# A change to a kernel

A Trainium2 kernel in Tile for eight cores. Each change is traced through the code before it is run; then its result is given, and at the end why.

## The inputs

From the reference program:

~~~python
D_MODEL = 1024
BATCH = 1
SEQ = 256
DEPTH = 2
GRID_W = 64
CTX_LEN = 256
NA_HEADS = 8
NA_HEAD_DIM = 64
NA_WIDTH = NA_HEADS * NA_HEAD_DIM
NA_KR_MAX = 8
NA_KC = 16
SC_WIDTH = D_MODEL - NA_WIDTH
SC_CONV_W = 3
IN_WIDTH = 3 * NA_WIDTH + 3 * SC_WIDTH
CONF_CONV_W = 31
N_EXPERTS = 16
N_GROUPS = 4
EXPERTS_PER_GROUP = N_EXPERTS // N_GROUPS
TOP_K = 2
EXPERT_FF = 512
N_EVEN = (DEPTH + 1) // 2
N_ODD = DEPTH // 2
EPS = 1e-6
kernel_name = "hybrid_natten_shortconv_conformer_grouped_moe_dit"
SPLITS = [NA_WIDTH, 2 * NA_WIDTH, 3 * NA_WIDTH, 3 * NA_WIDTH + SC_WIDTH, 3 * NA_WIDTH + 2 * SC_WIDTH]
_drawn_inputs = setup_float32
def setup_float32(seed: int = 0) -> dict:
    key = jax.random.key(0)
    ks = iter(jax.random.split(key, 32))
    nrm = lambda shape, s: jax.random.normal(next(ks), shape, jnp.float32) * s
    d = D_MODEL
    return {
        "x": nrm((BATCH, SEQ, d), 1.0),
        "c": nrm((BATCH, d), 1.0),
        "ctx": nrm((BATCH, CTX_LEN, d), 1.0),
        "c_ctx": nrm((d,), 1.0),
        "norm1_g": 1.0 + nrm((DEPTH, d), 0.02),
        "norm2_g": 1.0 + nrm((DEPTH, d), 0.02),
        "w_mod": nrm((DEPTH, d, 6 * d), 0.5 * d ** -0.5),
        "b_mod": nrm((DEPTH, 6 * d), 0.02),
        "na_w_in": nrm((N_EVEN, d, IN_WIDTH), d ** -0.5),
        "na_rpb": nrm((N_EVEN, NA_HEADS, 2 * NA_KR_MAX - 1, 2 * NA_KC - 1), 0.02),
        "sc_conv_w": nrm((N_EVEN, SC_CONV_W, SC_WIDTH), SC_CONV_W ** -0.5),
        "ab_w_out": nrm((N_EVEN, d, d), d ** -0.5),
        "cf_pw1_w": nrm((N_ODD, d, 2 * d), d ** -0.5),
        "cf_pw1_b": nrm((N_ODD, 2 * d), 0.02),
        "cf_dw_w": nrm((N_ODD, CONF_CONV_W, d), CONF_CONV_W ** -0.5),
        "cf_dw_b": nrm((N_ODD, d), 0.02),
        "cf_ln_g": 1.0 + nrm((N_ODD, d), 0.02),
        "cf_ln_b": nrm((N_ODD, d), 0.02),
        "cf_pw2_w": nrm((N_ODD, d, d), d ** -0.5),
        "cf_pw2_b": nrm((N_ODD, d), 0.02),
        "router_w": nrm((d, N_EXPERTS), d ** -0.5),
        "router_b": nrm((N_EXPERTS,), 0.01),
        "moe_w1": nrm((DEPTH, N_EXPERTS, d, EXPERT_FF), d ** -0.5),
        "moe_w3": nrm((DEPTH, N_EXPERTS, d, EXPERT_FF), d ** -0.5),
        "moe_w2": nrm((DEPTH, N_EXPERTS, EXPERT_FF, d), EXPERT_FF ** -0.5),
        "final_g": 1.0 + nrm((d,), 0.02),
    }
def setup_float32(seed=0):
    import zlib
    import numpy as np
    out = dict(_drawn_inputs(seed))
    spreads = {}
    factors = {'na_rpb': 64.0,
     'cf_pw1_b': 5.407,
     'cf_ln_g': 16.992,
     'cf_ln_b': 7.218,
     'cf_pw2_b': 13.894,
     'final_g': 8.093}
    for name, (base, spread) in spreads.items():
        noise = np.random.default_rng([zlib.crc32(name.encode()), seed]).standard_normal(out[name].shape)
        drawn = base * np.exp(spread * noise) if base else spread * noise
        out[name] = __import__('jax').numpy.asarray(drawn.astype(out[name].dtype))
    for name, factor in factors.items():
        out[name] = (out[name] * factor).astype(out[name].dtype)
    return out
def setup_inputs():
    return {k: jnp.asarray(v).astype(jnp.bfloat16) for k, v in setup_float32(0).items()}
~~~

## The kernel

This version passes the check below. Parts that the changes do not touch are left out, as marked.

~~~python
import numpy as np
import ml_dtypes
import concourse.bass as bass
from concourse import mybir
from concourse.expressions import smax, smin
BF = mybir.dt.bfloat16
F32 = mybir.dt.float32
I32 = mybir.dt.int32
ALU = mybir.AluOpType
AF = mybir.ActivationFunctionType
AX = mybir.AxisListType
RG = [list(range(8))]
EPS = 1e-6
D = 1024
CAP = 128
def input_shard_spec():
    a = ("core_a", "core_b", "hbm")
    return {
        "na_rpb": (None, a, None, None),
        "sc_conv_w": (None, None, a),
        "ab_w_out": (None, None, a),
        "cf_dw_w": (None, None, a),
        "cf_dw_b": (None, a),
        "cf_pw2_w": (None, None, a),
        "cf_pw2_b": (None, a),
    }
def host_consts():
    ident = np.eye(128, dtype=np.float32)
# ... lines 29 to 38 left out
    v01 = np.tile(valid, (2, 4))
    vneg = (v01 - 1.0) * 30000.0
    upper = upper + 1024.0 * ident
    iota = np.tile(np.arange(128, dtype=np.float32), (128, 1))
    bf = np.concatenate([ident, flip, upper, ones, v01, vneg, iota], axis=1)
    return bf.astype(ml_dtypes.bfloat16)
def kernel(tc, ins, outs):
    nc = tc.nc
    V, S, G, T, SP = nc.vector, nc.scalar, nc.gpsimd, nc.tensor, nc.sync
    pid = nc.partition_id()
    cbf_d = nc.inline_tensor(host_consts(), name="kconst_bf")
    with tc.sbuf_pool(name="sb", bufs=1) as p, tc.psum_pool(name="pa", bufs=4) as pa, \
            tc.psum_pool(name="pb", bufs=2) as pb, tc.psum_pool(name="pss", bufs=2) as pss:
        def bank(pool, tag, dt=F32):
            return pool.tile([128, 512 if dt == F32 else 1024], dt, name=tag + ("f" if dt == F32 else "h"), tag=tag)
        def A4(dt=F32):
            return bank(pa, "a", dt)
        def B2(dt=F32):
            return bank(pb, "b", dt)
        def SM(dt=F32):
            return bank(pss, "s", dt)
        shared = {"abR": "R1", "pay4R": "R1", "pay8R": "R1", "sq": "sq", "sq4": "sq", "sq5": "sq", "sq8": "sq",
                  "pay5R": "payR", "tg": "PT", "gcs": "rbc", "us": "sgm", "early_a": "w1_1", "early_b": "w3_1", "early_c": "w2_1"}
        def sb(shape, dt, name):
            base = name[2:] if name[:2] in ("M0", "M1", "O0", "O1") and name[2:] != "x1" else name
            return p.tile(shape, dt, name=name, tag=shared.get(base, base))
        def wait_for(dma, inst):
            tc.add_manual_dep(dma.ins, inst.ins.name, mybir.DependencyInfo(mybir.DependencyClass.Sync, mybir.DependencyReason.DATA), reason="load window")
# ... lines 67 to 71 left out
        win = eb[:, 4096:7168].rearrange("p (k s c) -> p k s c", k=8, s=6)
        hT = ec[:, 0:4096].rearrange("p (k t) -> p k t", k=8)
        wmA = ec[:, 4096:6144].rearrange("p (k n) -> p k n", k=8)
        braw = ec[:, 6144:6656].rearrange("p (a b) -> p a b", a=2)
        bmask = ec[:, 6656:7168].rearrange("p (a b) -> p a b", a=2)
        prob = ec[:, 7168:8192].rearrange("p (a b) -> p a b", a=2)
        zer = sb([128, 512], BF, "zer")
# ... lines 79 to 81 left out
        S.dma_start(out=kb[:, 0:128], in_=cbf_d[:, 0:128])
        S.dma_start(out=ct[0:8, :], in_=ins["c"].rearrange("a (k d) -> (a k) d", d=128))
        S.dma_start(out=ct[8:16, :], in_=ins["c_ctx"].rearrange("(k d) -> k d", d=128))
# ... lines 85 to 88 left out
        S.dma_start(out=pr1[0:16, :], in_=ins["norm1_g"].rearrange("l (k d) -> (l k) d", d=128))
        S.dma_start(out=pr1[16:32, :], in_=ins["norm2_g"].rearrange("l (k d) -> (l k) d", d=128))
        S.dma_start(out=pr1[32:128, :], in_=ins["b_mod"].rearrange("l (k d) -> (l k) d", d=128))
        pr3 = sb([64, 128], BF, "pr3")
        V.memset(pr3[:], 0.0)
        wout = sb([128, 8, 128], BF, "wout")
        rw = sb([128, 8, 16], BF, "rw")
        rwo = sb([128, 16], BF, "rwo")
        rbr = sb([1, 16], BF, "rbr")
        dw = ins["cf_dw_w"][0]
        small = [(pr3[60:63, 64:128], ins["sc_conv_w"][0]), (pr3[28:44, 0:64], dw[0:31:2, 0:64]), (pr3[28:43, 64:128], dw[1:31:2, 0:64]),
                 (pr3[44:59, 0:64], dw[1:31:2, 64:128]), (pr3[44:60, 64:128], dw[0:31:2, 64:128]),
                 (pr3[0:8, :], ins["cf_ln_g"].rearrange("a (k d) -> (a k) d", d=128)), (pr3[8:16, :], ins["cf_ln_b"].rearrange("a (k d) -> (a k) d", d=128)),
                 (pr3[16:24, :], ins["final_g"].rearrange("(k d) -> k d", d=128)), (pr3[24:25, :], ins["cf_pw1_b"][0:1, bass.ds(pid * 128, 128)]),
                 (pr3[25:26, :], ins["cf_pw1_b"][0:1, bass.ds(pid * 128 + 1024, 128)]), (pr3[26:27, :], ins["cf_dw_b"][0:1, :]), (pr3[27:28, :], ins["cf_pw2_b"][0:1, :])]
        small += [(rwo[:], ins["router_w"][bass.ds(pid * 128, 128), :]), (rbr[:], ins["router_b"].rearrange("(a e) -> a e", a=1))]
        for o, i_ in small[0:6]:
# ... lines 106 to 116 left out
        def load_projections(gate):
            for s in (0, 1, 2, 4, 5, 3):
                d = SP.dma_start(out=win[:, :, s, :], in_=ins["na_w_in"][0].rearrange("(k p) n -> p k n", p=128)[:, :, bass.ds(s * 512 + pid * 64, 64)])
                wait_for(d, gate)
            SP.dma_start(out=kb[:, 128:1152], in_=cbf_d[:, 128:1152])
            rp = ins["na_rpb"][0, 0, 0, 0:1]
            for t in range(2):
                for rr in range(2):
                    r = 2 * t + rr
                    ap = bass.AP(tensor=rp.tensor, offset=(7 - r) * 31 - 48, ap=[[1, 64], [31, 4], [1, 64]])
                    SP.dma_start(out=braw[rr * 64:rr * 64 + 64, t, :].rearrange("p (a b) -> p a b", a=4), in_=ap)
            wmb = ins["w_mod"][0].rearrange("(k p) n -> p k n", p=128)
            big = [(wmB[:, h * 4:h * 4 + 4], wmb[:, h * 4:h * 4 + 4, bass.ds(pid * 512 + 2048, 512)]) for h in range(2)]
# ... lines 130 to 134 left out
        def weight(nm, l):
            if (nm, l) not in moe_w:
                moe_w[nm, l] = sb([128, 2, 4, 1024] if nm == "w2" else [128, 2, 8, 512], BF, f"{nm}_{l}")
            return moe_w[nm, l]
# ... lines 139 to 141 left out
        def ex(name, l, e):
            t = ins[name][l]
            return t[bass.ds(pid + 8 * e, 1)].rearrange("a r n -> (a r) n").rearrange("(k p) n -> p k n", p=128)
        def up_chunk(l, e, hf, j):
            sn = ("w1", "w3")[j]
            nm = "moe_" + sn
            return lambda: SP.dma_start(out=weight(sn, l)[:, e, :, hf * 256:hf * 256 + 256], in_=ex(nm, l, e)[:, :, hf * 256:hf * 256 + 256])
        def dn_chunk(l, e, n):
            return lambda: SP.dma_start(out=weight("w2", l)[:, e, :, n * 512:n * 512 + 512], in_=ex("moe_w2", l, e)[:, :, n * 512:n * 512 + 512])
        def moe_chunks(l):
            return [up_chunk(l, e, hf, j) for e in range(2) for hf in range(2) for j in range(2)] + [dn_chunk(l, e, n) for e in range(2) for n in range(2)]
# ... lines 153 to 160 left out
        def window(i, inst):
            for f in plan[i]:
                d = f()
                if inst is not None:
                    wait_for(d, inst)
        ident = kb[:, 0:128]
        flip = kb[:, 128:256]
        upper = kb[:, 256:384]
        onesb = kb[:, 384:512]
        v01 = kb[:, 512:768]
        vneg = kb[:, 768:1024]
        iota = iota2 = kb[:, 1024:1152]
        kf = sb([128, 128], F32, "kf")
        V.tensor_copy(kf[:], ident)
        identf = kf[:]
        id2 = sb([128, 64], BF, "id2")
        V.tensor_tensor(id2[:], ident[:, 0:64], ident[:, 64:128], op=ALU.add)
        epst = sb([128, 1], F32, "epst")
        V.memset(epst[:], EPS)
        def exchange(pairs, pattern, mode, stream=None):
            with tc.collective(replica_groups=RG, shared_outs=[d for d, _ in pairs], sems=len(pairs), stream=stream) as cc:
                incs = [cc.remote_dma_broadcast_einops(d, s_, remote_sem=sem, **{mode: pattern}) for (d, s_), sem in zip(pairs, cc.sems)]
                for (d, _), sem, inc in zip(pairs, cc.sems, incs):
                    cc.wait_inc(sem, inc, acquire=[d])
        def allgather(*pairs, stream=None):
            exchange(pairs, "R p f -> S p R f", "repeat", stream)
        def alltoall(*pairs):
            exchange(pairs, "R p S f -> S p R f", "rearrange")
        gates, hooks = {}, {}
        def follow(inst, prev):
            tc.add_manual_dep(inst.ins, prev.ins.name, mybir.DependencyInfo(mybir.DependencyClass.NoSync, mybir.DependencyReason.SCHED_ONLY), reason="issue order")
            return inst
        def table(name, after):
            follow(S.preload_act_table_set(name), after)
        LNEXP, SILU = "natural_log_exp_and_others", "silu_and_others"
        def rstd_of(ss, n, name, scale=1.0 / D):
            ln = sb([128, n], F32, name + "_ln")
            S.activation(ln[:], ss, AF.Ln, bias=epst[:], scale=scale)
            rs = sb([128, n], F32, name + "_rs")
            hooks["exp"] = S.activation(rs[:], ln[:], AF.Exp, scale=-0.5)
            return rs
        def warm(n, prev, dst, cols=512):
            for _ in range(n):
                m = T.matmul(dst[:, 0:cols], zer[:, 0:128], zer[:, 0:cols], start=True, stop=True)
                if prev is not None:
                    follow(m, prev)
            return m
        wt = A4()
        warm(7, None, wt)
        ctp = SM(BF)
        ctt = T.transpose(ctp[:, 0:16], ct[:], ident[0:16, 0:16])
        cte = sb([128, 16], F32, "cte")
        hooks["cte"] = S.activation(cte[:], ctp[:, 0:16], AF.Exp, scale=-1.0)
        V.tensor_scalar(cte[:], cte[:], 1e30, 1.0, op0=ALU.min, op1=ALU.add)
        V.reciprocal(cte[:], cte[:])
        sT = sb([128, 8, 2], BF, "sT")
        hooks["sT"] = V.tensor_tensor(sT[:].rearrange("p k v -> p v k"), ctp[:, 0:16].rearrange("p (v k) -> p v k", v=2), cte[:].rearrange("p (v k) -> p v k", v=2), op=ALU.mult)
        def modmm(w, nb, v, name, c0=0, stream=None, prev=None, prevc=None):
            ps = SM()
            for b in range(nb):
                for k in range(8):
                    mm = T.matmul(ps[:, b * v:b * v + v], w[:, k, c0 + b * 128:c0 + b * 128 + 128], sT[:, k, 0:v], start=(k == 0), stop=(k == 7))
                    if prev is not None:
                        follow(mm, prev)
            hooks["gemv"] = mm
            loc = sb([128, nb * v], F32, name + "_l")
            gates[name] = V.tensor_copy(loc[:], ps[:, 0:nb * v])
            if prevc is not None:
                follow(gates[name], prevc)
            al = sb([128, 8, nb * v], F32, name + "_a")
            allgather((al[:], loc[:]), stream=stream)
# ... lines 232 to 237 left out
        window(0, None)
        qkx, qkc = B2(), B2()
        prp = SM(BF)
        lprp = follow(T.transpose(prp[:, 0:128], pr1[:], ident), warm(3, hooks["gemv"], qkx))
        prm = sb([128, 128], F32, "prm")
        prmc = S.copy(prm[:], prp[:, 0:128])
        def g1n(l):
            return prm[:, l * 8:l * 8 + 8]
        def g2n(l):
            return prm[:, 16 + l * 8:24 + l * 8]
        def bm(l, c):
            return prm[:, 32 + l * 48 + c * 8:40 + l * 48 + c * 8]
        ssx = sb([128, 4], F32, "ssx")
        def square(i, prev):
            if i % 2 == 0:
                q = S.activation(xn[:, i, :], xin[:, i, :], AF.Square, accum_out=ssx[:, i:i + 1])
            else:
                q = V.scalar_tensor_tensor(xn[:, i, :], xin[:, i, :], 1.0, xin[:, i, :], op0=ALU.mult, op1=ALU.mult, accum_out=ssx[:, i:i + 1])
            return follow(q, prev)
        def normx(i, prev):
            return follow(V.tensor_scalar(xn[:, i, :], xin[:, i, :], rsx[i // 2][:, i % 2:i % 2 + 1], None, op0=ALU.mult), prev)
        square(0, hooks["cte"])
        q1 = square(1, hooks["sT"])
        follow(gates["modA"], q1)
        rsx = [rstd_of(ssx[:, 0:2], 2, "rsx0")]
        q2 = square(2, hooks["exp"])
        follow(prmc, q2)
        q3 = square(3, normx(1, normx(0, gates["modA"])))
        rsx.append(rstd_of(ssx[:, 2:4], 2, "rsx1"))
# ... lines 267 to 269 left out
        sh1 = sb([128, 8, 2], F32, "sh1")
        hooks["A1"] = V.tensor_tensor(A1[:], mA[:, 8:16, :], bm(0, 1).unsqueeze(2).to_broadcast([128, 8, 2]), op=ALU.add)
        V.tensor_tensor(sh1[:], mA[:, 0:8, :], bm(0, 0).unsqueeze(2).to_broadcast([128, 8, 2]), op=ALU.add)
        lastA = V.scalar_tensor_tensor(A1[:], A1[:], 1.0, g1n(0).unsqueeze(2).to_broadcast([128, 8, 2]), op0=ALU.add, op1=ALU.mult)
        follow(hooks["A1"], q3)
        lastn = normx(3, normx(2, lastA))
        ordered = lprp
        def pe(inst):
            nonlocal ordered
            if ordered is not None:
                follow(inst, ordered)
            ordered = inst
            return inst
        pst = []
        for v in range(2):
            if v == 1:
                ordered = warm(2, ordered, qkx)
            for kk in range(2):
                ps = A4(BF)
                pst.append(ps)
                for k4 in range(4):
                    for i in range(2):
                        pe(T.transpose(ps[:, (k4 * 2 + i) * 128:(k4 * 2 + i) * 128 + 128], xn[:, v * 2 + i, (kk * 4 + k4) * 128:(kk * 4 + k4) * 128 + 128], ident))
        for v in range(2):
            for kk in range(2):
                ps = pst[v * 2 + kk]
                for k4 in range(4):
                    k = kk * 4 + k4
                    if kk == 1:
                        S.activation(hT[:, k, v * 256:v * 256 + 256], ps[:, k4 * 256:k4 * 256 + 256], AF.Identity, bias=sh1[:, k, v:v + 1], scale=A1[:, k, v:v + 1])
                    else:
                        lastv = follow(V.tensor_scalar(hT[:, k, v * 256:v * 256 + 256], ps[:, k4 * 256:k4 * 256 + 256], A1[:, k, v:v + 1], sh1[:, k, v:v + 1], op0=ALU.mult, op1=ALU.add), lastn)
        follow(V.tensor_copy(xo[:], xin[:, 0:2, bass.ds(pid * 128, 128)]), lastv)
        vps = A4()
        def vproj(i):
            for k in range(8):
                pe(T.matmul(vps[:, i * 64:i * 64 + 64], hT[:, k, i * 128:i * 128 + 128], win[:, k, 2, :], start=(k == 0), stop=(k == 7)))
        for k in range(8):
            pe(T.matmul(qkx[:, 0:256], win[:, k, 0:2, :].rearrange("p s c -> p (s c)"), hT[:, k, 0:256], start=(k == 0), stop=(k == 7)))
        qT = sb([64, 256], BF, "qT")
        kT = sb([64, 512], BF, "kT")
        V.tensor_scalar(qT[:], qkx[0:64, 0:256], 0.125, None, op0=ALU.mult)
        V.tensor_copy(kT[:, 0:256], qkx[64:128, 0:256])
        for k in range(8):
            pe(T.matmul(qkc[0:64, 0:256], win[:, k, 1, :], hT[:, k, 256:512], start=(k == 0), stop=(k == 7)))
        V.tensor_copy(kT[:, 256:512], qkc[0:64, 0:256])
        pr3p = SM(BF)
        pe(T.transpose(pr3p[:, 0:64], pr3[:], ident[0:64, 0:64]))
        pm3 = sb([128, 64], F32, "pm3")
        S.copy(pm3[:], pr3p[:, 0:64])
        lng, lnb, fg = pm3[:, 0:8], pm3[:, 8:16], pm3[:, 16:24]
        dsc = sb([128, 3, 64], BF, "dsc")
        for j in range(3):
            S.activation(dsc[64:128, j, :], ident[64:128, 64:128], AF.Copy, scale=pm3[64:128, 60 + j:61 + j])
        for i in range(4):
            vproj(i)
        vv = sb([128, 4, 64], BF, "vv")
        S.copy(vv[:].rearrange("p a b -> p (a b)"), vps[:, 0:256])
        follow(V.tensor_tensor(bmask, braw, v01.unsqueeze(1).to_broadcast([128, 2, 256]), op=ALU.mult), lastv)
        V.tensor_tensor(bmask, bmask, vneg.unsqueeze(1).to_broadcast([128, 2, 256]), op=ALU.add)
        scs, nms = [], []
        for t in range(2):
            sc = B2()
            scs.append(sc)
            T.matmul(sc[:, 0:256], flip, bmask[:, t, :], start=True, stop=False)
            T.matmul(sc[:, 0:256], qT[:, t * 128:t * 128 + 128], kT[:, 0:256], start=False, stop=True)
            T.matmul(sc[:, 256:512], qT[:, t * 128:t * 128 + 128], kT[:, 256:512], start=True, stop=True)
        for t in range(2):
            nm = sb([128, 1], F32, f"nm{t}")
            nms.append(nm)
            lastmax = V.tensor_reduce(nm[:], scs[t][:], axis=AX.X, op=ALU.max, negate=True)
        rsums = []
        for t in range(2):
            rsum = sb([128, 1], F32, f"rsum{t}")
            rsums.append(rsum)
            S.activation(prob[:, t], scs[t][:], AF.Exp, bias=nms[t][:], accum_out=rsum[:])
        gh = A4()
        for k in range(8):
            T.matmul(gh[:, 0:256], win[:, k, 4:6, :].rearrange("p s c -> p (s c)"), hT[:, k, 0:256], start=(k == 0), stop=(k == 7))
        gbp = A4()
        for k in range(8):
            lgb = T.matmul(gbp[64:128, 0:256], win[:, k, 3, :], hT[:, k, 0:256], start=(k == 0), stop=(k == 7))
        gcs = sb([128, 256], F32, "gcs")
        S.copy(gcs[64:128, :], gh[0:64, 0:256])
        gbs = sb([128, 256], F32, "gbs")
        S.copy(gbs[64:128, :], gbp[64:128, 0:256])
        PT = sb([128, 4, 256], BF, "PT")
        def normalise(t):
            V.reciprocal(rsums[t][:], rsums[t][:])
            V.tensor_scalar(prob[:, t], prob[:, t], rsums[t][:], None, op0=ALU.mult)
            pt = A4(BF)
            for kt in range(4):
                last = T.transpose(pt[:, kt * 128:kt * 128 + 128], prob[:, t, kt * 128:kt * 128 + 128], ident)
            return pt, last
        pts = [normalise(0)]
        V.tensor_tensor(us[64:128, 1:257], gh[64:128, 0:256], gcs[64:128, :], op=ALU.mult)
        cap3 = SM()
        for j in range(3):
            T.matmul(cap3[64:128, 0:256], dsc[64:128, j, :], us[64:128, j:j + 256], start=(j == 0), stop=(j == 2))
        pts.append(normalise(1))
        ab = [sb([128, 128], BF, f"ab{t}") for t in range(2)]
        for t in range(2):
            V.tensor_copy(PT[:, :, t * 128:t * 128 + 128], pts[t][0][:, 0:512].rearrange("p (a b) -> p a b", a=4))
            p2 = V.tensor_tensor(ab[t][64:128, :], cap3[64:128, t * 128:t * 128 + 128], gbs[64:128, t * 128:t * 128 + 128], op=ALU.mult)
        for t in range(2):
            aps = SM()
            for kt in range(4):
                lpv = T.matmul(aps[0:64, 0:128], vv[:, kt, :], PT[:, kt, t * 128:t * 128 + 128], start=(kt == 0), stop=(kt == 3))
            p1 = S.copy(ab[t][0:64, :], aps[0:64, 0:128])
        abR = sb([128, 2, 8, 128], BF, "abR")
        allgather((abR[:, 0], ab[0][:]), (abR[:, 1], ab[1][:]))
        modB = modmm(wmB, 4, 1, "modB", stream="mod", prev=lpv)
        window(1, gates["modB"])
        xres = sb([128, 256], F32, "xres")
        xop = SM(BF)
        for i in range(2):
            T.transpose(xop[:, i * 128:i * 128 + 128], xo[:, i, :], ident)
        V.tensor_copy(xres[:], xop[:, 0:256])
        def biased(m, l, c, name):
            t = sb([128, 8], F32, name)
            V.tensor_tensor(t[:], m, bm(l, c), op=ALU.add)
            return t
        def own(t, name, prev=None):
            o = sb([128, 1], F32, name)
            c = V.tensor_copy(o[:], t[:, bass.ds(pid, 1)])
            if prev is not None:
                follow(c, prev)
            return o
        def scaled(m, l, c, g, name):
            t = biased(m, l, c, name)
            V.scalar_tensor_tensor(t[:], t[:], 1.0, g, op0=ALU.add, op1=ALU.mult)
            return t
        rwf = sb([128, 16], F32, "rwf")
        follow(V.tensor_copy(rwf[:], rwo[:]), p2)
        rbp = SM()
        T.matmul(rbp[:, 0:16], onesb[0:1, :], rbr[:], start=True, stop=True)
# ... lines 406 to 408 left out
        for g in range(4):
            V.tensor_tensor(rbx[:, g], rb[:, g * 4:g * 4 + 4].unsqueeze(1).to_broadcast([128, 4, 4]), dgm[:].rearrange("p (a b) -> p a b", a=4), op=ALU.add)
        def layer_consts(l, m, prev=None):
            n = f"L{l}"
            d = dict()
            def seq(inst):
                if d.get("last") is not None:
                    follow(inst, d["last"])
                d["last"] = inst
            d["last"] = prev
            def bias(c, nm):
                t = sb([128, 8], F32, nm)
                seq(V.tensor_tensor(t[:], m[:, (c - 2) * 8:(c - 2) * 8 + 8], bm(l, c), op=ALU.add))
                return t
            def pick(t, nm):
                o = sb([128, 1], F32, nm)
                seq(V.tensor_copy(o[:], t[:, bass.ds(pid, 1)]))
                return o
# ... lines 427 to 437 left out
            def token_bias(prev_pe, prev_v):
                cp = SM()
                for k in range(8):
                    mm = T.matmul(cp[:, 0:16], shh[:, k:k + 1].to_broadcast([128, 128]), rw[:, k, :], start=(k == 0), stop=(k == 7))
                    if prev_pe is not None:
                        follow(mm, prev_pe)
                ctok = sb([128, 16], F32, n + "ctok")
                c = V.tensor_copy(ctok[:], cp[:, 0:16])
                if prev_v is not None:
                    follow(c, prev_v)
                d["ctok"] = ctok
            d["token_bias"] = token_bias
            return d
        dj = sb([128, 32, 64], BF, "dj")
        def diagonals(a, b, prev):
            for j in range(a, b):
                follow(V.tensor_scalar(dj[:, j, :], id2[:], pm3[:, 28 + j:29 + j], None, op0=ALU.mult), prev)
        def out_stage(l, yps, res, d, win_i):
            n = f"O{l}"
# ... lines 457 to 471 left out
            for i in range(2):
                ltr = T.transpose(tp[:, i * 128:i * 128 + 128], xa[:, i * 128:i * 128 + 128], ident)
            d["token_bias"](ltr, stc)
            d["ltr"] = ltr
            pay = sb([128, 256], BF, n + "pay")
            rdy = S.copy(pay[:], tp[:, 0:256])
            stR = sb([128, 8, 34], F32, n + "stR")
            payR = sb([128, 8, 256], BF, n + "payR")
            allgather((stR[:], st[:]), (payR[:], pay[:]))
            window(win_i, rdy)
            return x1, payR, stR
        def moe(l, payR, stR, d, res, win_i, mid=None):
            n = f"M{l}"
            first = A4()
            warm(16, d["ltr"], first)
            red = sb([128, 2, 17], F32, n + "red")
# ... lines 488 to 496 left out
            sel = sb([128, 2, 16], F32, n + "sel")
            V.tensor_tensor(sel[:], sc[:], rb[:].unsqueeze(1).to_broadcast([128, 2, 16]), op=ALU.add)
            P = sb([128, 2, 4, 4, 4], F32, n + "P")
            for i in range(2):
                V.tensor_tensor(P[:, i], sc[:, i].rearrange("p (g e) -> p g e", g=4).unsqueeze(2).to_broadcast([128, 4, 4, 4]), rbx[:], op=ALU.add)
            V.tensor_tensor(P[:].rearrange("p i g a b -> p (i g a) b"), P[:].rearrange("p i g a b -> p (i g a) b"),
                            sel[:].rearrange("p i e -> p (i e)").unsqueeze(2).to_broadcast([128, 32, 4]), op=ALU.add)
            rm = sb([128, 2, 16], F32, n + "rm")
            V.reduce_max(rm[:].rearrange("p i e -> p (i e)"), P[:].rearrange("p i g a b -> p (i g a) b"), axis=AX.X)
            gm = sb([128, 2], F32, n + "gm")
            V.reduce_max(gm[:], rm[:], axis=AX.X)
            mask = sb([128, 2, 16], F32, n + "mask")
            V.tensor_tensor(mask[:], rm[:], gm[:].unsqueeze(2).to_broadcast([128, 2, 16]), op=ALU.is_ge)
            mko = sb([128, 2, 2], BF, n + "mko")
            V.tensor_copy(mko[:].unsqueeze(3), mask[:].rearrange("p i (h r) -> p i h r", h=2)[:, :, :, bass.ds(pid, 1)])
            mkb = sb([128, 2, 16], BF, n + "mkb")
            V.tensor_copy(mkb[:], mask[:])
# ... lines 514 to 520 left out
            for i in range(2):
                lcp = follow(T.matmul(cp[:, 0:16], onesb, mkb[:, i], start=(i == 0), stop=(i == 1)), lpp)
            warm(3, lcp, first)
            ci = sb([1, 2], I32, n + "ci")
# ... lines 525 to 531 left out
            top = sb([1, 1], I32, n + "top")
            follow(V.reduce_max(top[:], cp[0:1, 0:16], axis=AX.X), lsg)
            hg = sb([128, 2, 8, 128], BF, n + "hg")
            shape = [T.shape_register(2 * l + e) for e in range(2)]
            act = sb([128, 2, 4, 128], BF, n + "act")
            yc = sb([128, 2, 1024], BF, n + "yc")
            def gather(e):
                for kk in range(2):
                    ps = first if e + kk == 0 else A4()
                    for k4 in range(4):
                        for i in range(2):
                            lastg = T.matmul(ps[:, k4 * 128:k4 * 128 + 128], payR[:, kk * 4 + k4, i * 128:i * 128 + 128], sg[:, i, e], start=(i == 0), stop=(i == 1))
                    if kk == 0:
                        hooks["hg"] = V.tensor_tensor(hg[:, e, 0:4], ps[:].rearrange("p (a b) -> p a b", a=4), d["sh2"][:, 0:4].unsqueeze(2).to_broadcast([128, 4, 128]), op=ALU.add)
                    else:
                        for k4 in range(4):
                            k = 4 + k4
                            S.activation(hg[:, e, k], ps[:, k4 * 128:k4 * 128 + 128], AF.Identity, bias=d["sh2"][:, k:k + 1])
                return lastg
            def up(e, hf):
                ps = A4()
                for f in range(2):
                    for (w, o) in ((weight("w1", l), 0), (weight("w3", l), 256)):
                        for k in range(8):
                            fo = (hf * 2 + f) * 128
                            o_, m_ = ps[:, o + f * 128:o + f * 128 + 128], hg[:, e, k]
                            if k > 0:
                                o_, m_ = o_.shape_from_register(shape[e]), m_.shape_from_register(shape[e])
                            mm = T.matmul(o_, w[:, e, k, fo:fo + 128], m_, start=(k == 0), stop=(k == 7))
                            follow(mm, ms)
                si = sb([128, 256], F32, n + f"si{hf}")
                last = S.activation(si[:], ps[:, 0:256], AF.Silu)
                prod = V.tensor_tensor(act[:, e, hf * 2:hf * 2 + 2].rearrange("p a b -> p (a b)"), si[:], ps[:, 256:512], op=ALU.mult)
                hooks["prod"] = prod
                return last
            lastg = gather(0)
            if l == 0:
                diagonals(0, 10, hooks["hg"])
            cnt = [T.value_load(ci[0:1, e:e + 1], min_val=16, max_val=128) for e in range(2)]
            ms = T.move_shape(shape, [[(1, c)] for c in cnt])
            follow(ms, lastg)
            up(0, 0)
            gather(1)
            hg1 = hooks["hg"]
            up(0, 1)
            up(1, 0)
            last = up(1, 1)
            table(LNEXP, last)
            ws = sb([128, 2, 16], F32, n + "ws")
            V.tensor_tensor(ws[:], mask[:], sc[:], op=ALU.mult)
            wsum = sb([128, 2], F32, n + "wsum")
            V.reduce_sum(wsum[:], ws[:], axis=AX.X)
            V.reciprocal(wsum[:], wsum[:])
            gt = sb([128, 2, 2], F32, n + "gt")
            V.tensor_tensor(gt[:].unsqueeze(3), ws[:].rearrange("p i (h r) -> p i h r", h=2)[:, :, :, bass.ds(pid, 1)],
                            wsum[:].unsqueeze(2).unsqueeze(3).to_broadcast([128, 2, 2, 1]), op=ALU.mult)
            gs = sb([128, 2, 2, 128], BF, n + "gs")
            gtp = B2(BF)
            for i in range(2):
                for e in range(2):
                    g_ = V.tensor_scalar(gs[:, i, e], iota, pos[:, i, e:e + 1], gt[:, i, e:e + 1], op0=ALU.is_equal, op1=ALU.mult)
                    follow(g_, hg1)
                    T.transpose(gtp[:, e * 256 + i * 128:e * 256 + i * 128 + 128], gs[:, i, e], ident)
            gT = sb([128, 2, 256], BF, n + "gT")
            V.tensor_copy(gT[:].rearrange("p e t -> p (e t)"), gtp[:, 0:512])
            for e in range(2):
                for nn in range(2):
                    ps = A4()
                    for f in range(4):
                        lastd = T.matmul(ps[:], act[:, e, f], weight("w2", l)[:, e, f, nn * 512:nn * 512 + 512], start=(f == 0), stop=(f == 3))
                    if e == 1 and nn == 1:
                        S.copy(yc[:, e, 512:800], ps[:, 0:288])
                        V.tensor_copy(yc[:, e, 800:1024], ps[:, 288:512])
                    elif nn == 0:
                        S.copy(yc[:, e, 0:512], ps[:])
                    else:
                        V.tensor_copy(yc[:, e, 512:1024], ps[:])
                if e == 1 and mid is not None:
                    mid(lastd)
            def second_pass(sums):
                V.tensor_scalar(pos[:], pos[:], -float(CAP), None, op0=ALU.add)
                tp2 = A4(BF)
                for i in range(2):
                    for e in range(2):
                        V.tensor_scalar(sg[:, i, e], iota2, pos[:, i, e:e + 1], rs[:, i:i + 1], op0=ALU.is_equal, op1=ALU.mult)
                        V.tensor_scalar(gs[:, i, e], iota2, pos[:, i, e:e + 1], gt[:, i, e:e + 1], op0=ALU.is_equal, op1=ALU.mult)
                        T.transpose(tp2[:, e * 256 + i * 128:e * 256 + i * 128 + 128], gs[:, i, e], ident)
                V.tensor_copy(gT[:].rearrange("p e t -> p (e t)"), tp2[:, 0:512])
                for kk in range(4):
                    pg = A4()
                    for k2 in range(2):
                        for i in range(2):
                            T.matmul(pg[:, k2 * 256:k2 * 256 + 256], payR[:, kk * 2 + k2, i * 128:i * 128 + 128], sg[:, i].rearrange("p e s -> p (e s)"), start=(i == 0), stop=(i == 1))
                    for k2 in range(2):
                        k = kk * 2 + k2
                        V.tensor_scalar(hg[:, :, k], pg[:, k2 * 256:k2 * 256 + 256].rearrange("p (e s) -> p e s", e=2), d["sh2"][:, k:k + 1], None, op0=ALU.add)
                for e in range(2):
                    p1, p3 = A4(), A4()
                    for k in range(8):
                        T.matmul(p1[:], hg[:, e, k], weight("w1", l)[:, e, k], start=(k == 0), stop=(k == 7))
                    for k in range(8):
                        T.matmul(p3[:], hg[:, e, k], weight("w3", l)[:, e, k], start=(k == 0), stop=(k == 7))
                    for hf in range(2):
                        c = slice(hf * 256, hf * 256 + 256)
                        si = sb([128, 256], F32, n + f"si{hf}")
                        lsi = S.activation(si[:], p1[:, c], AF.Silu)
                        V.tensor_tensor(yc[:, e, c], si[:], p3[:, c], op=ALU.mult)
                    pt = A4(BF)
                    for f in range(4):
                        T.transpose(pt[:, f * 128:f * 128 + 128], yc[:, e, f * 128:f * 128 + 128], ident)
                    V.tensor_copy(act[:, e].rearrange("p f s -> p (f s)"), pt[:, 0:512])
                    for nn in range(2):
                        pd = A4()
                        for f in range(4):
                            T.matmul(pd[:], act[:, e, f], weight("w2", l)[:, e, f, nn * 512:nn * 512 + 512], start=(f == 0), stop=(f == 3))
                        V.tensor_copy(yc[:, e, nn * 512:nn * 512 + 512], pd[:])
                table(LNEXP, lsi)
                for kk in range(4):
                    pd = A4()
                    for k2 in range(2):
                        k = kk * 2 + k2
                        for e in range(2):
                            T.matmul(pd[:, k2 * 256:k2 * 256 + 256], yc[:, e, k * 128:k * 128 + 128], gT[:, e], start=(e == 0), stop=(e == 1))
                    for t in range(2):
                        V.tensor_copy(a2i[t][:, kk * 2:kk * 2 + 2], pd[:].rearrange("p (k t c) -> p k t c", k=2, t=2)[:, :, t])
                alltoall((hg[:, 0], a2i[0][:]), (hg[:, 1], a2i[1][:]))
                for r in range(8):
                    T.matmul(sums, ident, hg[:, :, r], start=(r == 0), stop=(r == 7))
                V.scalar_tensor_tensor(res[:], sums, d["g2o"][:], res[:], op0=ALU.mult, op1=ALU.add)
            a2i = [sb([128, 8, 128], BF, n + f"a2i{t}") for t in range(2)]
            a2o = [sb([128, 8, 128], BF, n + f"a2o{t}") for t in range(2)]
            for t in range(2):
                for kk in range(2):
                    ps = A4()
                    for k4 in range(4):
                        k = kk * 4 + k4
                        for e in range(2):
                            lsc = T.matmul(ps[:, k4 * 128:k4 * 128 + 128], yc[:, e, k * 128:k * 128 + 128], gT[:, e, t * 128:t * 128 + 128], start=(e == 0), stop=(e == 1))
                    o = a2i[t][:, kk * 4:kk * 4 + 4].rearrange("p a b -> p (a b)")
                    S.copy(o[:, 0:288], ps[:, 0:288])
                    rdy = V.tensor_copy(o[:, 288:512], ps[:, 288:512])
            alltoall((a2o[0][:], a2i[0][:]), (a2o[1][:], a2i[1][:]))
            window(win_i, rdy)
            if l == 0:
                diagonals(10, 18, rdy)
            ps = B2()
            warm(3, lsc, ps)
            most = nc.values_load(top[0:1, 0:1], min_val=0, max_val=256)
            with tc.If(most > CAP, preferred_fallthrough_block=False):
                second_pass(ps[:, 256:512])
            for t in range(2):
                for r in range(8):
                    T.matmul(ps[:, t * 128:t * 128 + 128], ident, a2o[t][:, r, :], start=(r == 0), stop=(r == 7))
            return ps[:, 0:256]
        def chan_sum(dst, src):
            for i in range(2):
                m = T.matmul(dst[:, i:i + 1], src[:, i * 128:i * 128 + 128], onesb[:, 0:1], start=True, stop=True)
            return m
        lay0 = layer_consts(0, modB[:].rearrange("p r b -> p (r b)"), p2)
        yps = B2()
        for t in range(2):
            for k in range(8):
                T.matmul(yps[:, t * 128:t * 128 + 128], wout[:, k, :], abR[:, t, k, :], start=(k == 0), stop=(k == 7))
        x1, payR, stR = out_stage(0, yps[:, 0:256], xres[:], lay0, 2)
        c1 = {}
        def early_mod(prev):
            m = modmm(wmC, 2, 1, "modC1", stream="mod", prev=prev)
            m = m[:].rearrange("p r b -> p (r b)")
            c1["sh1b"] = biased(m[:, 0:8], 1, 0, "sh1b")
            c1["A1b"] = scaled(m[:, 8:16], 1, 1, g1n(1), "A1b")
            c1["A1bo"] = own(c1["A1b"], "A1bo")
        m0s = moe(0, payR, stR, lay0, x1, 3, early_mod)
        sh1b, A1bo = c1["sh1b"], c1["A1bo"]
        fgo = own(fg, "fgo", hooks["prod"])
        lngo = own(lng, "lngo", hooks["prod"])
        lnbo = own(lnb, "lnbo", hooks["prod"])
        x2 = sb([128, 256], F32, "x2")
        pay4 = sb([128, 2, 128], BF, "pay4")
        sq = sb([128, 256], BF, "sq4")
        pay4R = sb([128, 2, 8, 128], BF, "pay4R")
        st4R = sb([128, 8, 2], F32, "st4R")
        lp = SM()
        for t in range(2):
            c = slice(t * 128, t * 128 + 128)
            V.scalar_tensor_tensor(x2[:, c], m0s[:, c], lay0["g2o"][:], x1[:, c], op0=ALU.mult, op1=ALU.add)
            V.tensor_scalar(pay4[:, t], x2[:, c], A1bo[:], None, op0=ALU.mult)
            S.activation(sq[:, c], x2[:, c], AF.Square)
            lcs = T.matmul(lp[:, t:t + 1], sq[:, c], onesb[:, 0:1], start=True, stop=True)
        st4 = sb([128, 2], F32, "st4")
        rdy4 = V.tensor_copy(st4[:], lp[:, 0:2])
        allgather((pay4R[:, 0], pay4[:, 0]), (pay4R[:, 1], pay4[:, 1]), (st4R[:], st4[:]))
        diagonals(18, 32, rdy4)
        window(4, rdy4)
        sh1h = sb([128, 8], BF, "sh1h")
        V.tensor_copy(sh1h[:], sh1b[:])
        cap = SM()
        for h in range(2):
            for k in range(8):
                T.matmul(cap[:, h:h + 1], pw1[:, k, h * 128:h * 128 + 128], sh1h[:, k:k + 1], start=(k == 0), stop=(k == 7))
        cab = sb([128, 2], F32, "cab")
        V.tensor_tensor(cab[:], cap[:, 0:2], pm3[:, 24:26], op=ALU.add)
        ss4 = sb([128, 2], F32, "ss4")
        V.reduce_sum(ss4[:], st4R[:].rearrange("p r f -> p f r"), axis=AX.X)
        rs4 = rstd_of(ss4[:], 2, "rs4")
        pag = [B2() for _ in range(2)]
        def bcast(v, dst):
            for i in range(2):
                m = T.matmul(dst[:, i * 128:i * 128 + 128], v[:, i:i + 1].to_broadcast([128, 128]), identf, start=True, stop=True)
            return m
        def pw1mm(h):
            for k in range(8):
                last = T.matmul(pag[h][:, 0:256].rearrange("p (t c) -> p t c", t=2), pw1[:, k, h * 128:h * 128 + 128], pay4R[:, :, k], start=(k == 0), stop=(k == 7))
            return last
# ... lines 745 to 756 left out
        V.scalar_tensor_tensor(uw[0:64, 0, 15:271], tg[0:64, 0], cab[0:64, 0:1], sgm[0:64], op0=ALU.add, op1=ALU.mult)
        table(LNEXP, S.copy(uw[64:128, 0, 14:270], uw[0:64, 0, 15:271]))
        V.scalar_tensor_tensor(uw[64:128, 1, 15:271], tg[64:128, 0], cab[64:128, 0:1], sgm[64:128], op0=ALU.add, op1=ALU.mult)
        lastu = V.tensor_copy(uw[0:64, 1, 14:270], uw[64:128, 1, 15:271])
# ... lines 761 to 783 left out
        gb2 = sb([128, 1], F32, "gb2")
        follow(V.tensor_tensor(gb2[:], pm3[:, 27:28], lay1["g1o"][:], op=ALU.mult), lay1["last"])
        V.tensor_scalar(x2b[:], x2[:], gb2[:], None, op0=ALU.add)
        s5 = sb([128, 4], F32, "s5")
# ... lines 788 to 794 left out
        rs5 = rstd_of(dv[:], 2, "rs5")
        table(SILU, hooks["exp"])
        bpm, bpr = SM(), SM()
        lbm = bcast(nmu, bpm)
# ... lines 799 to 823 left out
        for i in range(2):
# ... lines 825 to 827 left out
            V.tensor_scalar(xf[:, t], x4[:, t], fgo[:], None, op0=ALU.mult)
            T.transpose(tp[:, t], xf[:, t], ident)
            T.matmul(lp8[:, i:i + 1], sq8[:, t], onesb[:, 0:1], start=True, stop=True)
            if i == 0:
                S.copy(pay8[:, i], tp[:, t])
            else:
                V.tensor_copy(pay8[:, i], tp[:, t])
        st8 = sb([128, 2], F32, "st8")
        S.copy(st8[:], lp8[:, 0:2])
        allgather((pay8R[:, 0], pay8[:, 0]), (st8R[:], st8[:]), (pay8R[:, 1], pay8[:, 1]))
        ss8 = sb([128, 2], F32, "ss8")
# ... lines 839 to 845 left out
~~~

## The check

Each version is built for the chip and then run in the instruction-level simulator with its race detector on. The run must end, and the outputs must be finite and agree with the reference within bounds. A version can fail by a data race, a semaphore race, a deadlock, NaN or inf, wrong values, a read of memory that it has not written, or a refusal by the build. The simulator fills memory that was never written with NaN and refuses most reads of bytes that still belong to an earlier tile. Tile gives a tile its slot at its first write; tiles of one tag take their slots in the order in which the code first writes them, while other ready work may be reordered; a deadlock over slots is found when the kernel is built.

## Change 1, to the kernel above

~~~diff
--- before.py
+++ after.py
@@ -300,32 +300,26 @@
                     else:
                         lastv = follow(V.tensor_scalar(hT[:, k, v * 256:v * 256 + 256], ps[:, k4 * 256:k4 * 256 + 256], A1[:, k, v:v + 1], sh1[:, k, v:v + 1], op0=ALU.mult, op1=ALU.add), lastn)
         follow(V.tensor_copy(xo[:], xin[:, 0:2, bass.ds(pid * 128, 128)]), lastv)
-        vps = A4()
-        def vproj(i):
-            for k in range(8):
-                pe(T.matmul(vps[:, i * 64:i * 64 + 64], hT[:, k, i * 128:i * 128 + 128], win[:, k, 2, :], start=(k == 0), stop=(k == 7)))
         for k in range(8):
             pe(T.matmul(qkx[:, 0:256], win[:, k, 0:2, :].rearrange("p s c -> p (s c)"), hT[:, k, 0:256], start=(k == 0), stop=(k == 7)))
         qT = sb([64, 256], BF, "qT")
         kT = sb([64, 512], BF, "kT")
         V.tensor_scalar(qT[:], qkx[0:64, 0:256], 0.125, None, op0=ALU.mult)
-        V.tensor_copy(kT[:, 0:256], qkx[64:128, 0:256])
+        kx = V.tensor_copy(kT[:, 0:256], qkx[64:128, 0:256])
         for k in range(8):
-            pe(T.matmul(qkc[0:64, 0:256], win[:, k, 1, :], hT[:, k, 256:512], start=(k == 0), stop=(k == 7)))
-        V.tensor_copy(kT[:, 256:512], qkc[0:64, 0:256])
+            pe(T.matmul(qkc[:, 0:256], win[:, k, 1:3, :].rearrange("p s c -> p (s c)"), hT[:, k, 256:512], start=(k == 0), stop=(k == 7)))
+        kc = follow(V.tensor_copy(kT[:, 256:512], qkc[0:64, 0:256]), kx)
+        vT = sb([128, 256], BF, "vT")
+        S.copy(vT[64:128, :], qkc[64:128, 0:256])
         pr3p = SM(BF)
-        pe(T.transpose(pr3p[:, 0:64], pr3[:], ident[0:64, 0:64]))
+        lpe = pe(T.transpose(pr3p[:, 0:64], pr3[:], ident[0:64, 0:64]))
         pm3 = sb([128, 64], F32, "pm3")
         S.copy(pm3[:], pr3p[:, 0:64])
         lng, lnb, fg = pm3[:, 0:8], pm3[:, 8:16], pm3[:, 16:24]
         dsc = sb([128, 3, 64], BF, "dsc")
         for j in range(3):
             S.activation(dsc[64:128, j, :], ident[64:128, 64:128], AF.Copy, scale=pm3[64:128, 60 + j:61 + j])
-        for i in range(4):
-            vproj(i)
-        vv = sb([128, 4, 64], BF, "vv")
-        S.copy(vv[:].rearrange("p a b -> p (a b)"), vps[:, 0:256])
-        follow(V.tensor_tensor(bmask, braw, v01.unsqueeze(1).to_broadcast([128, 2, 256]), op=ALU.mult), lastv)
+        follow(V.tensor_tensor(bmask, braw, v01.unsqueeze(1).to_broadcast([128, 2, 256]), op=ALU.mult), kx)
         V.tensor_tensor(bmask, bmask, vneg.unsqueeze(1).to_broadcast([128, 2, 256]), op=ALU.add)
         scs, nms = [], []
         for t in range(2):
@@ -348,11 +342,18 @@
             T.matmul(gh[:, 0:256], win[:, k, 4:6, :].rearrange("p s c -> p (s c)"), hT[:, k, 0:256], start=(k == 0), stop=(k == 7))
         gbp = A4()
         for k in range(8):
-            lgb = T.matmul(gbp[64:128, 0:256], win[:, k, 3, :], hT[:, k, 0:256], start=(k == 0), stop=(k == 7))
+            T.matmul(gbp[:, 0:256], win[:, k, 2:4, :].rearrange("p s c -> p (s c)"), hT[:, k, 0:256], start=(k == 0), stop=(k == 7))
         gcs = sb([128, 256], F32, "gcs")
         S.copy(gcs[64:128, :], gh[0:64, 0:256])
         gbs = sb([128, 256], F32, "gbs")
         S.copy(gbs[64:128, :], gbp[64:128, 0:256])
+        S.copy(vT[0:64, :], gbp[0:64, 0:256])
+        vps = A4(BF)
+        for i in range(4):
+            b = 64 * (i // 2)
+            T.transpose(vps[:, i * 64:i * 64 + 64], vT[b:b + 64, (i % 2) * 128:(i % 2) * 128 + 128], ident[b:b + 64, b:b + 64])
+        vv = sb([128, 4, 64], BF, "vv")
+        S.copy(vv[:].rearrange("p a b -> p (a b)"), vps[:, 0:256])
         PT = sb([128, 4, 256], BF, "PT")
         def normalise(t):
             V.reciprocal(rsums[t][:], rsums[t][:])
@@ -566,7 +567,7 @@
                 return last
             lastg = gather(0)
             if l == 0:
-                diagonals(0, 10, hooks["hg"])
+                diagonals(0, 12, hooks["hg"])
             cnt = [T.value_load(ci[0:1, e:e + 1], min_val=16, max_val=128) for e in range(2)]
             ms = T.move_shape(shape, [[(1, c)] for c in cnt])
             follow(ms, lastg)
@@ -577,6 +578,8 @@
             up(1, 0)
             last = up(1, 1)
             table(LNEXP, last)
+            if l == 0:
+                diagonals(12, 20, hooks["prod"])
             ws = sb([128, 2, 16], F32, n + "ws")
             V.tensor_tensor(ws[:], mask[:], sc[:], op=ALU.mult)
             wsum = sb([128, 2], F32, n + "wsum")
@@ -605,7 +608,9 @@
                     elif nn == 0:
                         S.copy(yc[:, e, 0:512], ps[:])
                     else:
-                        V.tensor_copy(yc[:, e, 512:1024], ps[:])
+                        ycv = V.tensor_copy(yc[:, e, 512:1024], ps[:])
+                        if l == 0:
+                            diagonals(20, 32, ycv)
                 if e == 1 and mid is not None:
                     mid(lastd)
             def second_pass(sums):
@@ -672,8 +677,6 @@
                     rdy = V.tensor_copy(o[:, 288:512], ps[:, 288:512])
             alltoall((a2o[0][:], a2i[0][:]), (a2o[1][:], a2i[1][:]))
             window(win_i, rdy)
-            if l == 0:
-                diagonals(10, 18, rdy)
             ps = B2()
             warm(3, lsc, ps)
             most = nc.values_load(top[0:1, 0:1], min_val=0, max_val=256)
@@ -720,7 +723,6 @@
         st4 = sb([128, 2], F32, "st4")
         rdy4 = V.tensor_copy(st4[:], lp[:, 0:2])
         allgather((pay4R[:, 0], pay4[:, 0]), (pay4R[:, 1], pay4[:, 1]), (st4R[:], st4[:]))
-        diagonals(18, 32, rdy4)
         window(4, rdy4)
         sh1h = sb([128, 8], BF, "sh1h")
         V.tensor_copy(sh1h[:], sh1b[:])
~~~

### Trace

1. The diff, hunk by hunk.
   - The early `vps` tile and `vproj` go. The context K matmul widens to `win[:, k, 1:3, :]` into all 128 partitions of `qkc`.
   - A new tile `vT` [128, 256] BF is added, and `S.copy(vT[64:128, :], qkc[64:128, 0:256])` writes its upper half.
   - `kc`, `kx` and `lpe` are new names. The `bmask` multiply now follows `kx`.
   - The `gbp` matmul widens to `win[:, k, 2:4, :]` and all partitions, and the name `lgb` goes.
   - `vT[0:64]` is copied from `gbp[0:64]`. Four transposes fill a BF `vps` of tag "a", and `vv` is copied from it.
   - The `diagonals` calls become 0-12, 12-20 and 20-32, all inside `moe` for l = 0. The ones after the alltoall and after the allgather go.

2. Widened context matmul. Slots 1 and 2 of `win` are K and V, adjacent 64-wide slices, so "p s c -> p (s c)" gives 128 stationary columns. `qkc[:, 0:256]` takes K on partitions 0-63 and V on 64-127. With k = 0 starting, k = 3 adding and k = 7 stopping, one group owns the 256 columns. `kT[:, 256:512]` still reads `qkc[0:64]`, and the ScalarE copy reads partitions 64-127 into partitions 64-127 of `vT`. Both readers depend on the k = 7 write, and Tile serializes the two engines on one bank. Sound.

3. Widened `gbp` matmul. Slots 2 and 3 are V and the gate, so V lands on partitions 0-63 and the gate on 64-127. `S.copy(gbs[64:128, :], gbp[64:128, 0:256])` therefore still finds the gate where it did before. `load_projections` loads s = 0, 1, 2, 4, 5, 3, so both slots are written. The x tokens come from `hT[:, k, 0:256]`, which makes `vT[0:64]` the V of x and `vT[64:128]` the V of the context. This half closes too.

4. Is the layout of `vv` preserved? For i = 0: b = 0, columns 0-127, x tokens 0-127. For i = 1: b = 0, columns 128-255. For i = 2: b = 64, columns 0-127, context tokens 0-127. For i = 3: b = 64, columns 128-255. Each output is [128 tokens, 64 channels] at columns i*64. The old `vproj(i)` used `hT[:, k, i * 128:...]`, the same token order. `ident[64:128, 64:128]` is an identity living on partitions 64-127, so operand partitions agree. Input and output are both BF; each run of 64 elements is even and starts on a 4-byte boundary (byte offsets 0, 128, 256, 384). The values would be right if the writes land.

5. How do the four transposes sit on the array? A transpose is a matmul whose contraction rows are the partitions of its input. For i = 0 and 1 those are partitions 0-63, row groups 0 and 1: row tile 0 of height 64. For i = 2 and 3 they are partitions 64-127: row tile 64. The outputs all cover partitions 0-127 of one tile, `vps = A4(BF)`, bytes 0-511 of each partition. That is a single 2 KiB bank, all four quadrants.

6. Does anything keep i = 1 and i = 2 apart? The Trainium skill's PSUM page says that different row tiles may not access the same bank at the same time, that the ISA does not restrict this and software must synchronize. Two such TensorE writes in one bank × quadrant were measured to raise PSUM_COLLISION. Its TensorE page says that matmuls on different row groups run concurrently, starting about 4 ns apart.

   In the code, the four calls are a bare loop of `T.transpose(vps[:, i * 64:i * 64 + 64], ...)` on one queue. No `pe`, no `follow`, and no other instruction is named between them; even a `follow` here would be NoSync, an issue order only. Tile gives two TensorE instructions queue order alone, which is named as enough except across row tiles, the case at hand.

7. Could input readiness separate them? `vT[64:128]` is written early, right after `qkc`; `vT[0:64]` is written after `gbp`. If i = 0 and 1 wait for the later copy, then i = 2, already satisfied, issues directly behind i = 1. Queue order keeps 2 and 3 behind 0 and 1, yet it is not a wait on the completion of the earlier transpose writes. That order leaves a row-0 and a row-64 write into one bank with no semaphore between them. The suspicion stands.

8. Is there a printed counterpart showing this pairing is ordered otherwise? The `cap3` matmuls use `dsc[64:128]` and `us[64:128]`, row tile 64 for all three. The score matmuls mix a 128-row `flip` product with 64-row ones at row 0, not two 64-row tiles at different positions. Nothing printed puts row tiles 0 and 64 into one bank, so the new loop is a new kind of access.

9. Tag "a" slots (4). Order of first writes: `wt`, four of `pst`, `gh`, `gbp`, `vps`, `pt0`, `pt1`. The first four can take the four slots; each later one needs a slot that an earlier tile has released. `pt1` needs one of `gh`, `gbp`, `vps` or `pt0` released; the readers of `gh` are the `gcs` copy and the `us` multiply, both traced before `normalise(1)`. `vps` can take a `pst` slot freed by the `hT` evacuations. No cycle.

10. Diagonals. 0-12, 12-20 and 20-32 write each of the 32 `dj` slots once. The third sits in the `else` that only e = 0, nn = 1 reaches, since e = 1, nn = 1 takes the first branch; it runs once. `hooks["prod"]` is set by `up(1, 1)` before use. `pm3` columns 28-59 are written long before. All of it precedes the layer 1 convolution. The removed calls took no waits beyond issue-order edges.

11. Names and space. `lgb` appears in no other printed line; lines left out after it cannot be checked. `lastv` keeps its `xo` use. `bmask` follows `kx`, an earlier VectorE instruction, so no cycle. `vT` adds 512 bytes per partition, and the whole total cannot be formed from the printed part.

12. Weighing. The dataflow, layout, slots and diagonals hold. The single fault is the bank shared by transposes from row tiles 0 and 64, unordered beyond queue position on every schedule. It should be reported as a PSUM bank conflict, a data race, before any wrong value is compared. The remaining doubt is whether the check models row-tile concurrency for transposes.

Verdict before the run: it fails with a data race (chance of passing: 23 in 100).

### Result

The version failed with a data race.

~~~text
concourse.bass_interp.WorkerRaceCondition: Worker process crashed during simulation: 2 (exit code 1), 3 (exit code 1), 4 (exit code 1), 5 (exit code 1), 6 (exit code 1), 7 (exit code 1), 8 (exit code 1)
Worker 2 raised bass_rust.PsumBankConflict: PSUM bank conflict (core 1): PE WRITE(ah_395) and the earlier PE WRITE(ah_395) both use PSUM bank 2, partitions 0-31, and nothing orders them: the earlier instruction is PE instruction #218 and engine PE is only synchronized with PE instructions through #208. PSUM collision: two Tensor Engine matmuls from different row tiles (stationary operands at SBUF partitions 0 and 64, tiling mode 64x128) write the same PSUM bank quadrant (partitions 0-127 and 0-127) without ordering. The PE array runs different row tiles of one tiling mode concurrently; on trn2 [cut]
Prior Instruction I-397 :  PE Matmult out=[dt.bfloat16@ah_395_set+64:[[1024, 128], [1, 64]]] in=[dt.bfloat16@kb_120_set:[[1152, 64], [1, 64]], dt.bfloat16@vT_344_set+128:[[256, 64], [1, 128]]] start_tensor_calc=True stop_tensor_calc=True is_transpose=True tile_size=(64, 128) tile_position=(0, 0) ldweights=False  layer=timed_kernel
Current Instruction I-398 :  PE Matmult out=[dt.bfloat16@ah_395_set+128:[[1024, 128], [1, 64]]] in=[dt.bfloat16@kb_120_set+73792:[[1152, 64], [1, 64]], dt.bfloat16@vT_344_set+16384:[[256, 64], [1, 128]]] start_tensor_calc=True stop_tensor_calc=True is_transpose=True tile_size=(64, 128) tile_position=(64, 0) ldweights=False  layer=timed_kernel
Prior Instruction Traceback:
File "kernel.py", line 354, in kernel
T.transpose(vps[:, i * 64:i * 64 + 64], vT[b:b + 64, (i % 2) * 128:(i % 2) * 128 + 128], ident[b:b + 64, b:b + 64])
~~~

## Trying a fix

Steps 5 and 6 found it: I-397 is `i` = 1 at row 0, I-398 is `i` = 2 at row 64, both in `ah_395`. All writes need one row tile. Full 128-row transposes supply it without another bank; `vv` then needs its blocks reindexed.

~~~diff
--- before.py
+++ after.py
@@ -350,7 +350,6 @@
         S.copy(vT[0:64, :], gbp[0:64, 0:256])
         vps = A4(BF)
-        for i in range(4):
-            b = 64 * (i // 2)
-            T.transpose(vps[:, i * 64:i * 64 + 64], vT[b:b + 64, (i % 2) * 128:(i % 2) * 128 + 128], ident[b:b + 64, b:b + 64])
+        for i in range(2):
+            T.transpose(vps[:, i * 128:i * 128 + 128], vT[:, i * 128:i * 128 + 128], ident)
         vv = sb([128, 4, 64], BF, "vv")
         S.copy(vv[:].rearrange("p a b -> p (a b)"), vps[:, 0:256])
@@ -376,5 +375,5 @@
             aps = SM()
             for kt in range(4):
-                lpv = T.matmul(aps[0:64, 0:128], vv[:, kt, :], PT[:, kt, t * 128:t * 128 + 128], start=(kt == 0), stop=(kt == 3))
+                lpv = T.matmul(aps[0:64, 0:128], vv[:, (kt % 2) * 2 + kt // 2, :], PT[:, kt, t * 128:t * 128 + 128], start=(kt == 0), stop=(kt == 3))
             p1 = S.copy(ab[t][0:64, :], aps[0:64, 0:128])
         abR = sb([128, 2, 8, 128], BF, "abR")
~~~

Both transposes use all 128 rows, so no two row tiles meet in `vps`. The blocks come out as x 0, context 0, x 1, context 1; `kt` = 0, 1, 2, 3 must read 0, 2, 1, 3, which the new index gives. Tiles, slots and space are unchanged, and `vT` is fully written before either transpose. The remaining risk is a later fault in the moved diagonals or a left-out reader of `vv`, which seems small. Chance of passing: 90 in 100.

The patched version passed the check.

The run bears out the cause and the index order 0, 2, 1, 3; the patched version was not run on a chip. The patch cures the fault. "All writes need one row tile" is too strong: a second PSUM tile for the context pair would also have kept the row tiles apart. In the patch each transpose waits for both copies.

## Why change 1 failed

The deciding rule is in the Trainium skill's PSUM page: different row tiles may not write one bank at the same time, and software must order them. Queue order is not enough there. Before the change, `vproj` multiplied full 128-row slices of `hT` and `win`, so every write to `vps` came from one row tile.

A chip would likely show the fault too: the page measured error 1004 for such matmul writes at four or more fp32 columns. This transpose pair itself was not run on one.

The trace in hindsight. Steps 5 and 6 decided it, and the run settles step 12's doubt whether the check models row-tile concurrency for transposes.

The failing version was built and reached the simulator, so step 9's "No cycle" holds.

Step 11 left `lgb` and the space total to unprinted lines; the patched version changes neither against the failing one, and it passed. Its pass also bears out steps 2, 3 and 10.

To carry over. When a change leaves TensorE matmuls or transposes of fewer than 128 rows in different row tiles, or moves the outputs of such ones, check whether their outputs share a PSUM bank and quadrant with only queue order between them.
